# A change to a kernel

A Trainium2 kernel in Tile. Each change is traced through the code before it is run; then its result is given, and at the end why.

## The inputs

From the reference program:

~~~python
D_MODEL = 1024
BATCH = 1
SEQ = 256
DEPTH = 2
HEAD_DIM = 64
MIX_WIDTH = D_MODEL
MOBA_HEADS = 6
MLSTM_HEADS = 4
SWA_Q_HEADS = 6
SWA_KV_HEADS = 2
MOBA_WIDTH = MOBA_HEADS * HEAD_DIM
MLSTM_WIDTH = MLSTM_HEADS * HEAD_DIM
SWA_Q_WIDTH = SWA_Q_HEADS * HEAD_DIM
SWA_KV_WIDTH = SWA_KV_HEADS * HEAD_DIM
MOBA_BLOCK = 256
MOBA_TOPK = 3
MOBA_Q_CHUNK = 64
MLSTM_CHUNK = 64
CONV_WIDTH = 4
SWA_WINDOW = 128
ROPE_THETA = 10000.0
D_FF = 4 * D_MODEL
NORM_EPS = 1e-6
IN_SPLITS = (MOBA_WIDTH, MOBA_WIDTH, MOBA_WIDTH, SWA_Q_WIDTH, SWA_KV_WIDTH, SWA_KV_WIDTH, 2 * MLSTM_WIDTH, MLSTM_WIDTH, MLSTM_WIDTH, MLSTM_HEADS, MLSTM_HEADS)
IN_WIDTH = sum(IN_SPLITS)
kernel_name = 'hybrid_moba_mlstm_swa_block'
_drawn_inputs = setup_inputs
def setup_inputs(seed: int = 0) -> dict:
    key = jax.random.key(seed)
    ks = jax.random.split(key, 17)
    f32 = jnp.float32
    def nrm(k, shape, scale):
        return jax.random.normal(k, shape, f32) * scale
    return {
        'x': nrm(ks[0], (BATCH, SEQ, D_MODEL), 1.0),
        'ln1': 1.0 + nrm(ks[1], (DEPTH, D_MODEL), 0.02),
        'w_in': nrm(ks[2], (DEPTH, D_MODEL, IN_WIDTH), D_MODEL ** -0.5),
        'conv_w': nrm(ks[3], (DEPTH, CONV_WIDTH, 2 * MLSTM_WIDTH), CONV_WIDTH ** -0.5),
        'conv_b': nrm(ks[4], (DEPTH, 2 * MLSTM_WIDTH), 0.02),
        'igate_b': nrm(ks[5], (DEPTH, MLSTM_HEADS), 0.1),
        'fgate_b': jnp.linspace(3.0, 6.0, MLSTM_HEADS, dtype=f32)[None] + nrm(ks[6], (DEPTH, MLSTM_HEADS), 0.1),
        'mlstm_norm': 1.0 + nrm(ks[7], (DEPTH, MLSTM_HEADS, HEAD_DIM), 0.02),
        'moba_q_norm': 1.0 + nrm(ks[8], (DEPTH, HEAD_DIM), 0.02),
        'moba_k_norm': 1.0 + nrm(ks[9], (DEPTH, HEAD_DIM), 0.02),
        'swa_q_norm': 1.0 + nrm(ks[10], (DEPTH, HEAD_DIM), 0.02),
        'swa_k_norm': 1.0 + nrm(ks[11], (DEPTH, HEAD_DIM), 0.02),
        'swa_sinks': nrm(ks[12], (DEPTH, SWA_Q_HEADS), 1.0),
        'w_out': nrm(ks[13], (DEPTH, MIX_WIDTH, D_MODEL), MIX_WIDTH ** -0.5),
        'ln2': 1.0 + nrm(ks[14], (DEPTH, D_MODEL), 0.02),
        'w_up': nrm(ks[15], (DEPTH, D_MODEL, D_FF), D_MODEL ** -0.5),
        'w_down': nrm(ks[16], (DEPTH, D_FF, D_MODEL), D_FF ** -0.5),
    }
def setup_inputs(seed=0):
    import zlib
    import numpy as np
    out = dict(_drawn_inputs(seed))
    spreads = {}
    factors = {'conv_b': 4.236,
     'igate_b': 64.0,
     'mlstm_norm': 4.718,
     'moba_q_norm': 8.0,
     'moba_k_norm': 8.0,
     'swa_q_norm': 8.0,
     'swa_k_norm': 8.0,
     'swa_sinks': 57.353}
    for name, (base, spread) in spreads.items():
        noise = np.random.default_rng([zlib.crc32(name.encode()), seed]).standard_normal(out[name].shape)
        drawn = base * np.exp(spread * noise) if base else spread * noise
        out[name] = __import__('jax').numpy.asarray(drawn.astype(out[name].dtype))
    for name, factor in factors.items():
        out[name] = (out[name] * factor).astype(out[name].dtype)
    return out
~~~

## The kernel

This version passes the check below.

~~~python
import logging
import math
from contextlib import ExitStack
import numpy as np
import concourse.bass as bass
import concourse.tile as tile
from concourse import mybir
from concourse._compat import with_exitstack
F32 = mybir.dt.float32
F32R = mybir.dt.float32r
BF16 = mybir.dt.bfloat16
I32 = mybir.dt.int32
AF = mybir.ActivationFunctionType
OP = mybir.AluOpType
AX = mybir.AxisListType
S = 256
D = 1024
DEPTH = 2
HD = 64
KC = D // 128
W_IN = 2824
FF = 4096
EPS = 1e-6
NEG = -1e30
UNIT = 1040
C_MQ, C_MK, C_MV, C_SQ, C_SK, C_XQK, C_XV = 0, 384, 768, 1152, 1536, 1792, 2304
@with_exitstack
def tile_hybrid_block(ctx: ExitStack, tc: tile.TileContext, x, ln1, w_in, conv_w, conv_b,
                      igate_b, fgate_b, mlstm_norm, moba_q_norm, moba_k_norm, swa_q_norm,
                      swa_k_norm, swa_sinks, w_out, ln2, w_up, w_down, rope, out):
    nc = tc.nc
    V, A, G, T = nc.vector, nc.scalar, nc.gpsimd, nc.tensor
    consts = ctx.enter_context(tc.tile_pool(name="consts", bufs=1))
    wpool = ctx.enter_context(tc.tile_pool(name="wpool", bufs=7))
    work = ctx.enter_context(tc.tile_pool(name="work", bufs=2))
    small = ctx.enter_context(tc.tile_pool(name="small", bufs=4))
    psum = ctx.enter_context(tc.tile_pool(name="psum", bufs=4, space=bass.MemoryType.PSUM))
    A.preload_act_table_set("natural_log_exp_and_others")
    def f32(ap):
        return ap.bitcast(F32)
    def bank(tag):
        return psum.tile([128, 512], F32, name=tag)
    def tmp():
        return work.tile([128, 512], F32, name="tmp", bufs=5)
    def split(hi, lo, src):
        A.activation(hi, src, AF.Copy)
        V.tensor_tensor(lo, src, f32(hi), op=OP.subtract)
    def bcast(src, n):
        return bass.AP(tensor=src.tensor, offset=src.offset, ap=[[0, 128], [1, n]])
    xs = consts.tile([128, 2, D], F32, name="xs")
    xv_ = x[0].rearrange("(b p) c -> p b c", p=128)
    nc.sync.dma_start(xs[:, 0], xv_[:, 0])
    class Unit:
        def __init__(self, src, kc0, nk, cols):
            self.kc0, self.nk, self.cols, self.src = kc0, nk, cols, src
            self.raw = None
        def load(self):
            n = self.nk * self.cols
            r = wpool.tile([128, UNIT], F32, name="raw", bufs=5)
            h = wpool.tile([128, UNIT], F32R, name="whi")
            l = wpool.tile([128, UNIT], F32R, name="wlo")
            shp = dict(k=self.nk)
            nc.sync.dma_start(r[:, :n].rearrange("p (k c) -> p k c", **shp), self.src)
            split(h[:, :n], l[:, :n], r[:, :n])
            self.hi = h[:, :n].rearrange("p (k c) -> p k c", **shp)
            self.lo = l[:, :n].rearrange("p (k c) -> p k c", **shp)
    def w_unit(w, c0, cols, kc0, nk):
        src = w[kc0 * 128:(kc0 + nk) * 128, c0:c0 + cols].rearrange("(k p) c -> p k c", p=128)
        return Unit(src, kc0, nk, cols)
    units = []
    plan = []
    for l in range(DEPTH):
        p = {}
        for key, c0, cols, cuts in (("g", C_XV, 520, 4), ("x", C_XQK, 512, 4),
                                    ("mq", C_MQ, 384, 4), ("mk", C_MK, 384, 4),
                                    ("mv", C_MV, 384, 4), ("sk", C_SK, 256, 2),
                                    ("sq", C_SQ, 384, 4)):
            nk = KC // cuts
            p[key] = [w_unit(w_in[l], c0, cols, i * nk, nk) for i in range(cuts)]
            units += p[key]
        p["o"] = [w_unit(w_out[l], 0, D, i, 1) for i in range(8)]
        units += p["o"]
        for j in range(FF // 512):
            p["up", j] = [w_unit(w_up[l], j * 512, 512, 2 * i, 2) for i in range(4)]
            p["dn", j] = [w_unit(w_down[l][j * 512:(j + 1) * 512], 0, D, i, 1) for i in range(4)]
        units += p["up", 0]
        for j in range(FF // 512):
            if j + 1 < FF // 512:
                units += p["up", j + 1]
            units += p["dn", j]
        plan.append(p)
    AHEAD = 6
    seen = [0]
    def need(us):
        last = max(units.index(u) for u in us)
        while seen[0] < min(len(units), last + 1 + AHEAD):
            units[seen[0]].load()
            seen[0] += 1
    def wk(us, kc):
        for u in us:
            if u.kc0 <= kc < u.kc0 + u.nk:
                return u.hi[:, kc - u.kc0], u.lo[:, kc - u.kc0]
    def load_upto(n):
        while seen[0] < min(len(units), n):
            units[seen[0]].load()
            seen[0] += 1
    g_rows = {}
    def load_g(which, l):
        t = work.tile([128, D], F32, name="grow", bufs=1)
        nc.sync.dma_start(t, bcast((ln1 if which == 1 else ln2)[l], D))
        g_rows[which, l] = t
    load_g(1, 0)
    nc.sync.dma_start(xs[:, 1], xv_[:, 1])
    load_upto(6)
    jp = consts.tile([128, 128], I32, name="jp")
    G.iota(jp, pattern=[[1, 128]], base=0, channel_multiplier=-1)
    ident = consts.tile([128, 128], F32, name="ident")
    V.tensor_scalar(ident, jp, 0.0, None, op0=OP.is_equal)
    identb = consts.tile([128, 128], BF16, name="identb")
    V.tensor_copy(identb, ident)
    eps_t = consts.tile([128, 1], F32, name="eps_t")
    V.memset(eps_t, EPS)
    mask_m = consts.tile([128, 384], BF16, name="mask_m")
    mask_s = consts.tile([128, 384], BF16, name="mask_s")
    mask_t = consts.tile([128, 128], BF16, name="mask_t")
    for m, c, op in ((mask_m, 0, OP.is_gt), (mask_m, 2, OP.is_gt), (mask_s, 0, OP.is_gt),
                     (mask_s, 1, OP.is_le), (mask_s, 2, OP.is_gt), (mask_t, 0, OP.is_lt)):
        V.tensor_scalar(m[:, c * 128:(c + 1) * 128], jp, 0.0, NEG, op0=op, op1=OP.mult)
    V.memset(mask_m[:, 128:256], 0.0)
    ones4 = consts.tile([4, S], F32, name="ones4")
    V.memset(ones4, 1.0)
    sel = consts.tile([36, 4, 128], F32R, name="sel")
    G.memset(f32(sel), 0.0)
    si = tmp().bitcast(I32)[0:36].rearrange("p (h c) -> p h c", h=4)
    G.iota(si, pattern=[[1, 4], [0, 128]], base=0, channel_multiplier=-1)
    V.tensor_scalar(sel[0:4], si[0:4], 0.0, None, op0=OP.is_equal)
    V.tensor_scalar(sel[32:36], si[32:36], -32.0, None, op0=OP.is_equal)
    nmx = consts.tile([36, 384], F32R, name="nmx")
    G.memset(f32(nmx), 0.0)
    rope_t = consts.tile([128, 2, 2, HD], F32, name="rope_t")
    nc.gpsimd.dma_start(rope_t, rope.rearrange("t (b p) c -> p t b c", p=128))
    class Layer:
        pass
    def load_small(l):
        L = Layer()
        q = nc.gpsimd
        gb = small.tile([128, 4, HD], F32, name="gb", bufs=1)
        for i, src in enumerate((moba_q_norm, moba_k_norm, swa_q_norm, swa_k_norm)):
            q.dma_start(gb[:, i], bcast(src[l], HD))
        cwr = small.tile([20, 128], F32, name="cwr", bufs=1)
        q.dma_start(cwr[0:16], conv_w[l].rearrange("t (b c) -> (t b) c", c=128))
        q.dma_start(cwr[16:20], conv_b[l].rearrange("(b c) -> b c", c=128))
        L.bi = small.tile([4, 1], F32, name="bi", bufs=1)
        q.dma_start(L.bi, igate_b[l][:, None])
        L.bf = small.tile([4, 1], F32, name="bf", bufs=1)
        q.dma_start(L.bf, fgate_b[l][:, None])
        L.mn = small.tile([128, 4, HD], F32, name="mn", bufs=1)
        q.dma_start(L.mn.rearrange("p h d -> p (h d)"),
                    bcast(mlstm_norm[l].rearrange("h d -> (h d)"), 256))
        L.sink = small.tile([128, 6], F32, name="sink", bufs=1)
        q.dma_start(L.sink, bcast(swa_sinks[l], 6))
        L.nsink = small.tile([128, 6], F32, name="nsink", bufs=1)
        G.tensor_scalar(L.nsink, L.sink, -1.0, None, op0=OP.mult)
        L.cg = small.tile([128, 4, 2, HD], F32, name="cg", bufs=1)
        L.sg = small.tile([128, 4, 2, HD], F32, name="sg", bufs=1)
        for i in range(4):
            for b in range(2):
                G.tensor_tensor(L.cg[:, i, b], rope_t[:, 0, b], gb[:, i], op=OP.mult)
                G.tensor_tensor(L.sg[:, i, b, 0:32], rope_t[:, 1, b, 0:32], gb[:, i, 32:64],
                                op=OP.mult)
                G.tensor_tensor(L.sg[:, i, b, 32:64], rope_t[:, 1, b, 32:64], gb[:, i, 0:32],
                                op=OP.mult)
        L.cwr = cwr
        return L
    def rsqrt(v, n, scale, post=1.0):
        w = small.tile([128, n], F32, name=f"rs_w{n}")
        V.tensor_scalar(w, v, scale, EPS, op0=OP.mult, op1=OP.add)
        y = small.tile([128, n], F32, name=f"rs_y{n}")
        A.activation(y, w, AF.Ln)
        A.activation(y, y, AF.Exp, scale=-0.5)
        t = small.tile([128, n], F32, name=f"rs_t{n}")
        V.tensor_tensor(t, y, y, op=OP.mult)
        V.tensor_tensor(t, t, w, op=OP.mult)
        V.tensor_scalar(t, t, -0.5 * post, 1.5 * post, op0=OP.mult, op1=OP.add)
        V.tensor_tensor(t, t, y, op=OP.mult)
        return t
    def norm_to_T(tb, which, l, hT, lT):
        g = g_rows[which, l]
        ss = small.tile([128, 2], F32, name="ss")
        for i in range(2):
            c = slice(i * 512, (i + 1) * 512)
            A.activation(tmp(), xs[:, tb, c], AF.Square, accum_out=ss[:, i:i + 1])
        s1 = small.tile([128, 1], F32, name="s1")
        V.tensor_tensor(s1, ss[:, 0:1], ss[:, 1:2], op=OP.add)
        r = rsqrt(s1, 1, 1.0 / D)
        for i in range(2):
            c = slice(i * 512, (i + 1) * 512)
            hn = tmp()
            V.scalar_tensor_tensor(hn, xs[:, tb, c], r, g[:, c], op0=OP.mult, op1=OP.mult)
            ps = bank("sm")
            for k in range(4):
                T.transpose(ps[:, k * 128:(k + 1) * 128], hn[:, k * 128:(k + 1) * 128], ident)
            pv = ps.rearrange("p (k c) -> p k c", k=4)
            ks = slice(i * 4, i * 4 + 4)
            ts = slice(tb * 128, tb * 128 + 128)
            split(hT[:, ks, ts], lT[:, ks, ts], pv)
    def three(ps, pairs, start=True, stop=True):
        n = len(pairs)
        for i, ((sh, sl), (mh, ml)) in enumerate(pairs):
            T.matmul(ps, sh, mh, start=start and i == 0, stop=False)
            T.matmul(ps, sh, ml, start=False, stop=False)
            T.matmul(ps, sl, mh, start=False, stop=stop and i == n - 1)
    def rope_norm(ps, nh, tb, L, gi, post, perm=None):
        n = nh * HD
        pv = ps.rearrange("p (h d) -> p h d", d=HD)
        sq = work.tile([128, 384], F32, name="rn_sq")
        A.activation(sq[:, :n], ps, AF.Square)
        ssq = small.tile([128, 6], F32, name="rn_ss")
        V.tensor_reduce(ssq[:, :nh], sq[:, :n].rearrange("p (h d) -> p h d", d=HD), AX.X, OP.add)
        r = rsqrt(ssq[:, :nh], nh, 1.0 / HD, post)
        qh = work.tile([128, 6, HD], F32, name="rn_q")[:, :nh]
        V.tensor_tensor(qh, pv, r[:, :, None].to_broadcast([128, nh, HD]), op=OP.mult)
        qs = work.tile([128, 6, HD], F32, name="rn_s")[:, :nh]
        for o, i in ((0, 32), (32, 0)):
            V.tensor_tensor(qs[:, :, o:o + 32], qh[:, :, i:i + 32],
                            L.sg[:, gi, tb, None, o:o + 32].to_broadcast([128, nh, 32]), op=OP.mult)
        V.tensor_tensor(qh, qh, L.cg[:, gi, tb, None, :].to_broadcast([128, nh, HD]), op=OP.mult)
        V.tensor_tensor(qh, qh, qs, op=OP.add)
        return qh.rearrange("p h d -> p (h d)")
    def to_T(src, n, dst):
        ps = bank("sm")
        for c in range(n):
            T.transpose(ps[:, c * 128:(c + 1) * 128], src[:, c * 128:(c + 1) * 128], ident)
        return ps
    def attention(qT, kT, vv, heads, mask, ys, sink=None, nsink=None):
        yps = None
        for h, qc, kc, base, kv in heads:
            b = slice(base, base + 64)
            ps = bank("sm")
            T.matmul(ps[:, 0:384], identb, mask, start=True, stop=False)
            T.matmul(ps[:, 0:128], qT[b, qc, 0:128], kT[b, kc, 0:128], start=False, stop=False)
            T.matmul(ps[:, 128:384], qT[b, qc, 128:256], kT[b, kc, 0:256], start=False, stop=True)
            nm = small.tile([128, 2], F32, name="at_nm")
            sm = small.tile([128, 2], F32, name="at_sm")
            p = work.tile([128, 384], F32, name="at_p", bufs=4)
            cuts = (slice(0, 128), slice(128, 384))
            for i, c in enumerate(cuts):
                V.tensor_reduce(nm[:, i:i + 1], ps[:, c], AX.X, OP.max, negate=True)
            if sink is not None:
                V.tensor_tensor(nm, nm, nsink[:, h:h + 1].to_broadcast([128, 2]), op=OP.min)
            for i, c in enumerate(cuts):
                A.activation(p[:, c], ps[:, c], AF.Exp, bias=nm[:, i:i + 1],
                             accum_out=sm[:, i:i + 1])
            if sink is not None:
                es = small.tile([128, 2], F32, name="at_es")
                A.activation(es, nm, AF.Exp, bias=sink[:, h:h + 1])
                V.tensor_tensor(sm, sm, es, op=OP.add)
            V.reciprocal(sm, sm)
            for i, c in enumerate(cuts):
                V.tensor_scalar(p[:, c], p[:, c], sm[:, i:i + 1], None, op0=OP.mult)
            pt = to_T(p, 3, None)
            pT = work.tile([128, 384], F32, name="at_pt", bufs=3)
            A.activation(pT, pt[:, 0:384], AF.Copy)
            if h % 2 == 0:
                yps = bank("sm")
            o = yps[(h % 2) * 64:(h % 2) * 64 + 64]
            d = slice(kv * HD, kv * HD + HD)
            T.matmul(o[:, 0:128], vv[0][:, d], pT[:, 0:128], start=True, stop=True)
            T.matmul(o[:, 128:256], vv[0][:, d], pT[:, 128:256], start=True, stop=False)
            T.matmul(o[:, 128:256], vv[1][:, d], pT[:, 256:384], start=False, stop=True)
            if h % 2 == 1:
                hi, lo = ys(h // 2)
                split(hi, lo, yps[:, 0:256])
    lay = load_small(0)
    for l in range(DEPTH):
        p = plan[l]
        L = lay
        hT = work.tile([128, KC, S], F32R, name="hT", bufs=1)
        lT = work.tile([128, KC, S], F32R, name="lT", bufs=1)
        def tok(kc, tb):
            ts = slice(tb * 128, tb * 128 + 128)
            return hT[:, kc, ts], lT[:, kc, ts]
        def proj(us, tb, c0, n, ps, view=None):
            pairs = []
            for kc in range(KC):
                h, lo = wk(us, kc)
                h, lo = h[:, c0:c0 + n], lo[:, c0:c0 + n]
                if view:
                    h, lo = view(h), view(lo)
                pairs.append((tok(kc, tb), (h, lo)))
            three(ps, pairs)
        yh = [None] * 4
        yl = [None] * 4
        def ytile(c):
            if yh[c // 2] is None:
                yh[c // 2] = work.tile([128, 2, S], F32R, name="fh", bufs=5)
                yl[c // 2] = work.tile([128, 2, S], F32R, name="fl", bufs=5)
            return yh[c // 2][:, c % 2], yl[c // 2][:, c % 2]
        norm_to_T(0, 1, l, hT, lT)
        need(p["g"])
        pg = {}
        for tb in range(2):
            if tb == 1:
                norm_to_T(1, 1, l, hT, lT)
            for i, (c0, n) in enumerate(((256, 264), (0, 256))):
                pg[tb, i] = bank("acc")
                proj(p["g"], tb, c0, n, pg[tb, i][:, :n])
        load_g(2, l)
        cw = small.tile([128, 20], F32, name="cw", bufs=1)
        cps = bank("sm")
        T.transpose(cps[:, 0:20], L.cwr, ident[0:20, 0:20])
        V.tensor_copy(cw, cps[:, 0:20])
        sig, vaug = [], []
        gps = bank("sm")
        for tb in range(2):
            gt = small.tile([128, 8], F32, name="gt")
            V.tensor_copy(gt, pg[tb, 0][:, 256:264])
            for i in range(2):
                c = i * 256 + tb * 128
                T.transpose(gps[0:4, c:c + 128], gt[:, i * 4:i * 4 + 4], ident)
            sg = work.tile([128, 256], F32, name="sig")
            A.activation(sg, pg[tb, 0][:, 0:256], AF.Exp, scale=-1.0)
            V.tensor_scalar(sg, sg, 1.0, None, op0=OP.add)
            V.reciprocal(sg, sg)
            sig.append(sg)
            va = work.tile([128, 4, 65], F32, name="vaug")
            G.memset(va[:, :, 64:65], 1.0)
            A.activation(va[:, :, 0:64], pg[tb, 1][:, 0:256].rearrange("p (h d) -> p h d", d=HD),
                         AF.Copy)
            vaug.append(va)
        def row(name):
            return work.tile([4, S], F32, name=name, bufs=1)
        fx, na, Bc, Gs, Ms = (row(n) for n in ("fx", "na", "Bc", "Gs", "Ms"))
        V.tensor_scalar(fx, gps[0:4, 256:512], L.bf, None, op0=OP.add)
        V.scalar_tensor_tensor(na, fx, -1.0, fx, op0=OP.mult, op1=OP.min)
        A.activation(na, na, AF.Exp)
        A.activation(na, na, AF.Ln, bias=1.0)
        V.scalar_tensor_tensor(fx, fx, 0.0, na, op0=OP.min, op1=OP.subtract)
        V.tensor_tensor_scan(Bc, ones4, fx, 0.0, OP.mult, OP.add)
        V.scalar_tensor_tensor(Gs, gps[0:4, 0:256], L.bi, Bc, op0=OP.add, op1=OP.subtract)
        V.tensor_tensor_scan(Ms, Gs, Gs, 0.0, OP.max, OP.max)
        V.tensor_scalar(nmx[0:4, 0:256], Ms, -1.0, None, op0=OP.mult)
        V.scalar_tensor_tensor(nmx[32:36, 0:256], Ms, -1.0, f32(nmx[0:4, 0:256]),
                               op0=OP.mult, op1=OP.subtract)
        V.tensor_copy(nmx[:, 256:384], f32(nmx[:, 128:256]))
        V.scalar_tensor_tensor(Bc, Bc, -1.0, Ms, op0=OP.mult, op1=OP.subtract)
        gcp = bank("sm")
        for tb in range(2):
            ts = slice(tb * 128, tb * 128 + 128)
            T.transpose(gcp[:, tb * 4:tb * 4 + 4], Gs[:, ts], ident[0:4, 0:4])
            T.transpose(gcp[:, 8 + tb * 4:12 + tb * 4], Bc[:, ts], ident[0:4, 0:4])
        gcol = small.tile([128, 2, 4], F32, name="gcol", bufs=1)
        ecol = small.tile([128, 2, 4], F32, name="ecol", bufs=1)
        V.tensor_copy(gcol.rearrange("p a b -> p (a b)"), gcp[:, 0:8])
        A.activation(ecol.rearrange("p a b -> p (a b)"), gcp[:, 8:16], AF.Exp)
        need(p["x"])
        lqk = work.tile([128, 4, S], F32, name="lqk", bufs=1)
        for half in range(2):
            ps = bank("acc")
            for i in range(2):
                cb = half * 2 + i
                pairs = []
                for kc in range(KC):
                    h, lo = wk(p["x"], kc)
                    cs = slice(cb * 128, cb * 128 + 128)
                    pairs.append(((h[:, cs], lo[:, cs]), (hT[:, kc], lT[:, kc])))
                three(ps[:, i * 256:(i + 1) * 256], pairs)
            z = tmp().rearrange("p (a b) -> p a b", a=2)
            for i in range(2):
                cb = half * 2 + i
                pc = ps[:, i * 256:(i + 1) * 256]
                V.tensor_scalar(z[:, i], pc, cw[:, 12 + cb:13 + cb], cw[:, 16 + cb:17 + cb],
                                op0=OP.mult, op1=OP.add)
                for j in range(1, 4):
                    V.scalar_tensor_tensor(z[:, i, j:], pc[:, :S - j],
                                           cw[:, (3 - j) * 4 + cb:(3 - j) * 4 + cb + 1], z[:, i, j:],
                                           op0=OP.mult, op1=OP.add)
            e = tmp().rearrange("p (a b) -> p a b", a=2)
            A.activation(e, z, AF.Exp, scale=-1.0)
            V.tensor_scalar(e, e, 1.0, None, op0=OP.add)
            V.reciprocal(e, e)
            V.tensor_tensor(lqk[:, half * 2:half * 2 + 2], z, e, op=OP.mult)
        nps = [bank("sm") for _ in range(2)]
        for h in range(4):
            b = slice((h % 2) * 64, (h % 2) * 64 + 64)
            qT, kT = lqk[b, h // 2], lqk[b, 2 + h // 2]
            wps = bank("sm")
            T.matmul(wps[:, 0:384], sel[:, h], nmx, start=True, stop=False)
            T.matmul(wps[:, 0:128], identb, mask_t, start=False, stop=False)
            T.matmul(wps[:, 256:384], identb, mask_t, start=False, stop=True)
            w = work.tile([128, 384], F32, name="at_p", bufs=4)
            A.activation(w[:, 0:256], wps[:, 0:256], AF.Exp, bias=gcol[:, 0, h:h + 1])
            A.activation(w[:, 256:384], wps[:, 256:384], AF.Exp, bias=gcol[:, 1, h:h + 1])
            sps = bank("sm")
            T.matmul(sps[:, 0:256], kT[:, 0:128], qT[:, 0:256], start=True, stop=True)
            T.matmul(sps[:, 256:384], kT[:, 128:256], qT[:, 128:256], start=True, stop=True)
            V.scalar_tensor_tensor(w, sps[:, 0:384], HD ** -0.5, w, op0=OP.mult, op1=OP.mult)
            d = slice(h * 65, h * 65 + 65)
            T.matmul(nps[0][:, d], w[:, 0:128], vaug[0][:, h], start=True, stop=True)
            T.matmul(nps[1][:, d], w[:, 128:256], vaug[0][:, h], start=True, stop=False)
            T.matmul(nps[1][:, d], w[:, 256:384], vaug[1][:, h], start=False, stop=True)
        for tb in range(2):
            nv = nps[tb][:, 0:260].rearrange("p (h d) -> p h d", d=65)
            dn = small.tile([128, 4, 1], F32, name="ml_d")
            V.tensor_copy(dn, nv[:, :, 64:65])
            V.scalar_tensor_tensor(dn, dn, -1.0, dn, op0=OP.mult, op1=OP.max)
            V.tensor_tensor(dn, dn, ecol[:, tb, :, None], op=OP.max)
            V.reciprocal(dn, dn)
            hh = work.tile([128, 4, HD], F32, name="ml_h")
            V.tensor_tensor(hh, nv[:, :, 0:64], dn.to_broadcast([128, 4, HD]), op=OP.mult)
            V.tensor_tensor(hh, hh, sig[tb].rearrange("p (h d) -> p h d", d=HD), op=OP.mult)
            sq = work.tile([128, 384], F32, name="rn_sq")
            sqv = sq[:, :256].rearrange("p (h d) -> p h d", d=HD)
            A.activation(sqv, hh, AF.Square)
            ssq = small.tile([128, 6], F32, name="rn_ss")
            V.tensor_reduce(ssq[:, 0:4], sqv, AX.X, OP.add)
            r = rsqrt(ssq[:, 0:4], 4, 1.0 / HD)
            V.tensor_tensor(hh, hh, r[:, :, None].to_broadcast([128, 4, HD]), op=OP.mult)
            V.tensor_tensor(hh, hh, L.mn, op=OP.mult)
            ps = to_T(hh.rearrange("p h d -> p (h d)"), 2, None)
            for c in range(2):
                hi, lo = ytile(3 + c)
                ts = slice(tb * 128, tb * 128 + 128)
                split(hi[:, ts], lo[:, ts], ps[:, c * 128:(c + 1) * 128])
        def qk_part(key, gi, post, name):
            need(p[key])
            dst = work.tile([128, 3, S], F32, name=name, bufs=1)
            for tb in range(2):
                ps = bank("acc")
                view = None
                o = ps[:, 0:384]
                if key == "sq":
                    view = lambda a: a.rearrange("p (k g d) -> p g k d", k=2, g=3)
                    o = o.rearrange("p (g k d) -> p g k d", k=2, g=3)
                proj(p[key], tb, 0, 384, o, view)
                r = rope_norm(ps[:, 0:384], 6, tb, L, gi, post)
                t = to_T(r, 3, None)
                A.activation(dst[:, :, tb * 128:(tb + 1) * 128],
                             t[:, 0:384].rearrange("p (c t) -> p c t", c=3), AF.Copy)
            return dst
        mqT = qk_part("mq", 0, HD ** -0.5, "mqT")
        mkT = qk_part("mk", 1, 1.0, "mkT")
        need(p["mv"])
        mv = []
        for tb in range(2):
            ps = bank("acc")
            proj(p["mv"], tb, 0, 384, ps[:, 0:384])
            v = work.tile([128, 384], F32, name="mv")
            A.activation(v, ps[:, 0:384], AF.Copy)
            mv.append(v)
        attention(mqT, mkT, mv, [(h, h // 2, h // 2, (h % 2) * 64, h) for h in range(6)],
                  mask_m, lambda i: ytile(i))
        need(p["sk"])
        skT = work.tile([128, 1, S], F32, name="skT", bufs=1)
        sv = []
        sqT = qk_part("sq", 2, HD ** -0.5, "sqT")
        for tb in range(2):
            ps = bank("acc")
            proj(p["sk"], tb, 0, 256, ps[:, 0:256])
            v = work.tile([128, 128], F32, name="sv")
            A.activation(v, ps[:, 128:256], AF.Copy)
            sv.append(v)
            r = rope_norm(ps[:, 0:128], 2, tb, L, 3, 1.0)
            t = to_T(r, 1, None)
            A.activation(skT[:, 0, tb * 128:(tb + 1) * 128], t[:, 0:128], AF.Copy)
        attention(sqT, skT, sv, [(h, h % 3, 0, (h // 3) * 64, h // 3) for h in range(6)],
                  mask_s, lambda i: ytile(5 + i), L.sink, L.nsink)
        h2 = work.tile([128, KC, S], F32R, name="hT", bufs=1)
        l2 = work.tile([128, KC, S], F32R, name="lT", bufs=1)
        need(p["o"])
        order = [3, 4, 0, 1, 2, 5, 6, 7]
        for tb in range(2):
            po = [bank("acc") for _ in range(2)]
            ts = slice(tb * 128, tb * 128 + 128)
            for n in range(2):
                cs = slice(n * 512, n * 512 + 512)
                pairs = []
                for kc in order:
                    h, lo = wk(p["o"], kc)
                    yhi, ylo = ytile(kc)
                    pairs.append(((yhi[:, ts], ylo[:, ts]), (h[:, cs], lo[:, cs])))
                three(po[n], pairs)
                V.tensor_tensor(xs[:, tb, cs], xs[:, tb, cs], po[n], op=OP.add)
            norm_to_T(tb, 2, l, h2, l2)
        if l + 1 < DEPTH:
            load_g(1, l + 1)
            lay = load_small(l + 1)
        rT = {}
        def square(ps, hi, lo):
            r = tmp()
            A.activation(r, ps, AF.Relu)
            V.tensor_tensor(r, r, r, op=OP.mult)
            split(hi, lo, r)
        def up(j):
            need(p["up", j])
            for q in range(2):
                hi = work.tile([128, 2, S], F32R, name="fh", bufs=5)
                lo = work.tile([128, 2, S], F32R, name="fl", bufs=5)
                rT[j, q] = hi, lo
                ps = bank("sm")
                for i in range(2):
                    cs = slice((q * 2 + i) * 128, (q * 2 + i) * 128 + 128)
                    pairs = []
                    for kc in range(KC):
                        wh, wl = wk(p["up", j], kc)
                        pairs.append(((wh[:, cs], wl[:, cs]), (h2[:, kc], l2[:, kc])))
                    three(ps[:, i * 256:(i + 1) * 256], pairs)
                square(ps, hi.rearrange("p a b -> p (a b)"), lo.rearrange("p a b -> p (a b)"))
        pd = {}
        def down(j, tb):
            need(p["dn", j])
            ts = slice(tb * 128, tb * 128 + 128)
            for n in range(2):
                cs = slice(n * 512, n * 512 + 512)
                if (tb, n) not in pd:
                    pd[tb, n] = bank("acc")
                pairs = []
                for f in range(4):
                    wh, wl = wk(p["dn", j], f)
                    hi, lo = rT[j, f // 2]
                    pairs.append(((hi[:, f % 2, ts], lo[:, f % 2, ts]), (wh[:, cs], wl[:, cs])))
                three(pd[tb, n], pairs, start=j == 0, stop=j == NJ - 1)
        def finish(tb):
            for n in range(2):
                cs = slice(n * 512, n * 512 + 512)
                V.tensor_tensor(xs[:, tb, cs], xs[:, tb, cs], pd[tb, n], op=OP.add)
                if l == DEPTH - 1:
                    nc.sync.dma_start(out[0, tb * 128:(tb + 1) * 128, cs], xs[:, tb, cs])
        NJ = FF // 512
        up(0)
        for j in range(NJ):
            if j + 1 < NJ:
                up(j + 1)
            for tb in range(2):
                down(j, tb)
                if j == NJ - 1:
                    finish(tb)
_INS = ["x", "ln1", "w_in", "conv_w", "conv_b", "igate_b", "fgate_b", "mlstm_norm", "moba_q_norm",
        "moba_k_norm", "swa_q_norm", "swa_k_norm", "swa_sinks", "w_out", "ln2", "w_up", "w_down"]
def _rope():
    f = np.float32
    inv = f(10000.0) ** (-np.arange(0, HD, 2, dtype=f) / f(HD))
    ang = np.arange(S, dtype=f)[:, None] * inv[None, :].astype(f)
    c, s = np.cos(ang).astype(f), np.sin(ang).astype(f)
    return np.stack([np.concatenate([c, c], 1), np.concatenate([-s, s], 1)])
def kernel(**inputs):
    import concourse.bacc as _bacc
    from concourse.bass_utils import run_bass_kernel_spmd as _run
    nc = _bacc.Bacc("TRN2", target_bir_lowering=False, num_devices=1)
    arrays, args = {}, []
    given = {n: np.ascontiguousarray(inputs[n]) for n in _INS}
    given["rope"] = _rope()
    for name, a in given.items():
        arrays[f"in_{name}_dram"] = a
        args.append(nc.dram_tensor(f"in_{name}_dram", a.shape, mybir.dt.from_np(a.dtype),
                                   kind="ExternalInput").ap())
    args.append(nc.dram_tensor("out_0_dram", (1, S, D), F32, kind="ExternalOutput").ap())
    with tile.TileContext(nc, schedule_with_timeline_sim=True) as tc:
        tile_hybrid_block(tc, *args)
    r = _run(nc, [arrays], core_ids=[0])
    return r.results[0]["out_0_dram"]
~~~

## The check

Each version is built for the chip and then run in the instruction-level simulator with its race detector on. The run must end, and the outputs must be finite and agree with the reference within bounds. A version can fail by a data race, a semaphore race, a deadlock, NaN or inf, wrong values, a read of memory that it has not written, or a refusal by the build. The simulator fills memory that was never written with NaN and refuses most reads of bytes that still belong to an earlier tile. Tile gives a tile its slot at its first write; tiles of one tag take their slots in the order in which the code first writes them, while other ready work may be reordered; a deadlock over slots is found when the kernel is built. The race detector takes semaphore waits and drains, with what follows from them, as order. Queue order serves between TensorE's matmuls and transposes, except in the row-tile case below; on another engine it does not order a compute instruction's write after an earlier compute instruction's read, whatever the distance. It also counts as data races, when nothing orders them, two engines on one PSUM bank and 32-partition quadrant, reads included; two matmuls from different row tiles of one tiling mode into one bank and quadrant; and two Pool instructions in which different Q7 cores both read or both write the same 16 partitions, the cores being counted from each operand's start partition. A wait on an engine's compute instruction covers its earlier compute instructions. Most reads of SBUF or PSUM bytes last written under another tensor's name are refused, padding included.

## Change 1, to the kernel above

~~~diff
--- before.py
+++ after.py
@@ -34,12 +34,12 @@
     wpool = ctx.enter_context(tc.tile_pool(name="wpool", bufs=7))
     work = ctx.enter_context(tc.tile_pool(name="work", bufs=2))
     small = ctx.enter_context(tc.tile_pool(name="small", bufs=4))
-    psum = ctx.enter_context(tc.tile_pool(name="psum", bufs=4, space=bass.MemoryType.PSUM))
+    psum = ctx.enter_context(tc.tile_pool(name="psum", bufs=8, space=bass.MemoryType.PSUM))
     A.preload_act_table_set("natural_log_exp_and_others")
     def f32(ap):
         return ap.bitcast(F32)
     def bank(tag):
-        return psum.tile([128, 512], F32, name=tag)
+        return psum.tile([128, 512], F32, name="ps")
     def tmp():
         return work.tile([128, 512], F32, name="tmp", bufs=5)
     def split(hi, lo, src):
@@ -67,6 +67,8 @@
     def w_unit(w, c0, cols, kc0, nk):
         src = w[kc0 * 128:(kc0 + nk) * 128, c0:c0 + cols].rearrange("(k p) c -> p k c", p=128)
         return Unit(src, kc0, nk, cols)
+    O_ORDER = [3, 4, 0, 1, 2, 5, 6, 7]
+    O_LAST = 3
     units = []
     plan = []
     for l in range(DEPTH):
@@ -78,7 +80,7 @@
             nk = KC // cuts
             p[key] = [w_unit(w_in[l], c0, cols, i * nk, nk) for i in range(cuts)]
             units += p[key]
-        p["o"] = [w_unit(w_out[l], 0, D, i, 1) for i in range(8)]
+        p["o"] = [w_unit(w_out[l], 0, D, i, 1) for i in O_ORDER]
         units += p["o"]
         for j in range(FF // 512):
             p["up", j] = [w_unit(w_up[l], j * 512, 512, 2 * i, 2) for i in range(4)]
@@ -90,15 +92,14 @@
             units += p["dn", j]
         plan.append(p)
     AHEAD = 6
+    DEEP = 2
     seen = [0]
-    def need(us):
-        last = max(units.index(u) for u in us)
-        while seen[0] < min(len(units), last + 1 + AHEAD):
-            units[seen[0]].load()
-            seen[0] += 1
+    def need(u):
+        load_upto(units.index(u) + 1 + AHEAD)
     def wk(us, kc):
         for u in us:
             if u.kc0 <= kc < u.kc0 + u.nk:
+                need(u)
                 return u.hi[:, kc - u.kc0], u.lo[:, kc - u.kc0]
     def load_upto(n):
         while seen[0] < min(len(units), n):
@@ -184,6 +185,10 @@
         V.tensor_scalar(t, t, -0.5 * post, 1.5 * post, op0=OP.mult, op1=OP.add)
         V.tensor_tensor(t, t, y, op=OP.mult)
         return t
+    def sigmoid(o, v):
+        A.activation(o, v, AF.Exp, scale=-1.0)
+        A.activation(o, o, AF.Ln, bias=1.0)
+        A.activation(o, o, AF.Exp, scale=-1.0)
     def norm_to_T(tb, which, l, hT, lT):
         g = g_rows[which, l]
         ss = small.tile([128, 2], F32, name="ss")
@@ -233,8 +238,9 @@
             T.transpose(ps[:, c * 128:(c + 1) * 128], src[:, c * 128:(c + 1) * 128], ident)
         return ps
     def attention(qT, kT, vv, heads, mask, ys, sink=None, nsink=None):
-        yps = None
-        for h, qc, kc, base, kv in heads:
+        cuts = (slice(0, 128), slice(128, 384))
+        y = {}
+        def scores(h, qc, kc, base, kv):
             b = slice(base, base + 64)
             ps = bank("sm")
             T.matmul(ps[:, 0:384], identb, mask, start=True, stop=False)
@@ -243,7 +249,6 @@
             nm = small.tile([128, 2], F32, name="at_nm")
             sm = small.tile([128, 2], F32, name="at_sm")
             p = work.tile([128, 384], F32, name="at_p", bufs=4)
-            cuts = (slice(0, 128), slice(128, 384))
             for i, c in enumerate(cuts):
                 V.tensor_reduce(nm[:, i:i + 1], ps[:, c], AX.X, OP.max, negate=True)
             if sink is not None:
@@ -258,19 +263,27 @@
             V.reciprocal(sm, sm)
             for i, c in enumerate(cuts):
                 V.tensor_scalar(p[:, c], p[:, c], sm[:, i:i + 1], None, op0=OP.mult)
+            return p
+        def values(p, h, qc, kc, base, kv):
             pt = to_T(p, 3, None)
             pT = work.tile([128, 384], F32, name="at_pt", bufs=3)
             A.activation(pT, pt[:, 0:384], AF.Copy)
             if h % 2 == 0:
-                yps = bank("sm")
-            o = yps[(h % 2) * 64:(h % 2) * 64 + 64]
+                y[h // 2] = bank("sm")
+            o = y[h // 2][(h % 2) * 64:(h % 2) * 64 + 64]
             d = slice(kv * HD, kv * HD + HD)
             T.matmul(o[:, 0:128], vv[0][:, d], pT[:, 0:128], start=True, stop=True)
             T.matmul(o[:, 128:256], vv[0][:, d], pT[:, 128:256], start=True, stop=False)
             T.matmul(o[:, 128:256], vv[1][:, d], pT[:, 256:384], start=False, stop=True)
             if h % 2 == 1:
                 hi, lo = ys(h // 2)
-                split(hi, lo, yps[:, 0:256])
+                split(hi, lo, y[h // 2][:, 0:256])
+        ps = {}
+        for n in range(len(heads) + DEEP):
+            if n < len(heads):
+                ps[n] = scores(*heads[n])
+            if n >= DEEP:
+                values(ps.pop(n - DEEP), *heads[n - DEEP])
     lay = load_small(0)
     for l in range(DEPTH):
         p = plan[l]
@@ -297,7 +310,6 @@
                 yl[c // 2] = work.tile([128, 2, S], F32R, name="fl", bufs=5)
             return yh[c // 2][:, c % 2], yl[c // 2][:, c % 2]
         norm_to_T(0, 1, l, hT, lT)
-        need(p["g"])
         pg = {}
         for tb in range(2):
             if tb == 1:
@@ -319,9 +331,8 @@
                 c = i * 256 + tb * 128
                 T.transpose(gps[0:4, c:c + 128], gt[:, i * 4:i * 4 + 4], ident)
             sg = work.tile([128, 256], F32, name="sig")
-            A.activation(sg, pg[tb, 0][:, 0:256], AF.Exp, scale=-1.0)
-            V.tensor_scalar(sg, sg, 1.0, None, op0=OP.add)
-            V.reciprocal(sg, sg)
+            V.tensor_scalar(sg, pg[tb, 0][:, 0:256], -80.0, None, op0=OP.max)
+            sigmoid(sg, sg)
             sig.append(sg)
             va = work.tile([128, 4, 65], F32, name="vaug")
             G.memset(va[:, :, 64:65], 1.0)
@@ -353,7 +364,6 @@
         ecol = small.tile([128, 2, 4], F32, name="ecol", bufs=1)
         V.tensor_copy(gcol.rearrange("p a b -> p (a b)"), gcp[:, 0:8])
         A.activation(ecol.rearrange("p a b -> p (a b)"), gcp[:, 8:16], AF.Exp)
-        need(p["x"])
         lqk = work.tile([128, 4, S], F32, name="lqk", bufs=1)
         for half in range(2):
             ps = bank("acc")
@@ -376,9 +386,8 @@
                                            cw[:, (3 - j) * 4 + cb:(3 - j) * 4 + cb + 1], z[:, i, j:],
                                            op0=OP.mult, op1=OP.add)
             e = tmp().rearrange("p (a b) -> p a b", a=2)
-            A.activation(e, z, AF.Exp, scale=-1.0)
-            V.tensor_scalar(e, e, 1.0, None, op0=OP.add)
-            V.reciprocal(e, e)
+            V.tensor_scalar(e, z, -80.0, None, op0=OP.max)
+            sigmoid(e, e)
             V.tensor_tensor(lqk[:, half * 2:half * 2 + 2], z, e, op=OP.mult)
         nps = [bank("sm") for _ in range(2)]
         for h in range(4):
@@ -423,7 +432,6 @@
                 ts = slice(tb * 128, tb * 128 + 128)
                 split(hi[:, ts], lo[:, ts], ps[:, c * 128:(c + 1) * 128])
         def qk_part(key, gi, post, name):
-            need(p[key])
             dst = work.tile([128, 3, S], F32, name=name, bufs=1)
             for tb in range(2):
                 ps = bank("acc")
@@ -440,7 +448,6 @@
             return dst
         mqT = qk_part("mq", 0, HD ** -0.5, "mqT")
         mkT = qk_part("mk", 1, 1.0, "mkT")
-        need(p["mv"])
         mv = []
         for tb in range(2):
             ps = bank("acc")
@@ -450,7 +457,6 @@
             mv.append(v)
         attention(mqT, mkT, mv, [(h, h // 2, h // 2, (h % 2) * 64, h) for h in range(6)],
                   mask_m, lambda i: ytile(i))
-        need(p["sk"])
         skT = work.tile([128, 1, S], F32, name="skT", bufs=1)
         sv = []
         sqT = qk_part("sq", 2, HD ** -0.5, "sqT")
@@ -467,20 +473,24 @@
                   mask_s, lambda i: ytile(5 + i), L.sink, L.nsink)
         h2 = work.tile([128, KC, S], F32R, name="hT", bufs=1)
         l2 = work.tile([128, KC, S], F32R, name="lT", bufs=1)
-        need(p["o"])
-        order = [3, 4, 0, 1, 2, 5, 6, 7]
-        for tb in range(2):
-            po = [bank("acc") for _ in range(2)]
+        po = [[bank("acc") for _ in range(2)] for _ in range(2)]
+        def mix(kcs, tb, start, stop):
             ts = slice(tb * 128, tb * 128 + 128)
+            for i, kc in enumerate(kcs):
+                h, lo = wk(p["o"], kc)
+                yhi, ylo = ytile(kc)
+                for n in range(2):
+                    cs = slice(n * 512, n * 512 + 512)
+                    three(po[tb][n], [((yhi[:, ts], ylo[:, ts]), (h[:, cs], lo[:, cs]))],
+                          start=start and i == 0, stop=stop and i == len(kcs) - 1)
+        for kc in O_ORDER[:-O_LAST]:
+            for tb in range(2):
+                mix([kc], tb, kc == O_ORDER[0], False)
+        for tb in range(2):
+            mix(O_ORDER[-O_LAST:], tb, False, True)
             for n in range(2):
                 cs = slice(n * 512, n * 512 + 512)
-                pairs = []
-                for kc in order:
-                    h, lo = wk(p["o"], kc)
-                    yhi, ylo = ytile(kc)
-                    pairs.append(((yhi[:, ts], ylo[:, ts]), (h[:, cs], lo[:, cs])))
-                three(po[n], pairs)
-                V.tensor_tensor(xs[:, tb, cs], xs[:, tb, cs], po[n], op=OP.add)
+                V.tensor_tensor(xs[:, tb, cs], xs[:, tb, cs], po[tb][n], op=OP.add)
             norm_to_T(tb, 2, l, h2, l2)
         if l + 1 < DEPTH:
             load_g(1, l + 1)
@@ -492,7 +502,6 @@
             V.tensor_tensor(r, r, r, op=OP.mult)
             split(hi, lo, r)
         def up(j):
-            need(p["up", j])
             for q in range(2):
                 hi = work.tile([128, 2, S], F32R, name="fh", bufs=5)
                 lo = work.tile([128, 2, S], F32R, name="fl", bufs=5)
@@ -508,7 +517,6 @@
                 square(ps, hi.rearrange("p a b -> p (a b)"), lo.rearrange("p a b -> p (a b)"))
         pd = {}
         def down(j, tb):
-            need(p["dn", j])
             ts = slice(tb * 128, tb * 128 + 128)
             for n in range(2):
                 cs = slice(n * 512, n * 512 + 512)
~~~

### Trace

1. The hunks, in order.
 - `psum` gets `bufs=8`, and `bank` uses the one name `"ps"`. The tags `sm` and `acc` (4 slots each) become one tag of 8.
 - `O_ORDER` and `O_LAST` are added; `p["o"]` units are built in `O_ORDER`.
 - `need` takes one unit and calls `load_upto`; `wk` calls `need(u)`. `DEEP = 2` is added and the group-wide `need(...)` calls go.
 - `sigmoid` (Exp, Ln, Exp) replaces Exp, add, reciprocal for `sg` and `e`, behind a clamp at -80.
 - `attention` is split into `scores` and `values`, with `values` two heads behind.
 - The output projection becomes `mix`, with four banks `po[tb][n]` open at once.

2. PSUM space. One tile is 512 fp32 = 2048 bytes per partition, which is one bank. 8 × 2048 = 16384 bytes, the whole 16 KiB. The earlier 4 + 4 gave the same sum, so the build has room.

3. Can one tag of 8 lock up? First writes follow code order, so the live tiles are counted in that order.
 - Gate part: `pg` holds 4 and a norm bank makes 5. Later `cps` and then `gps` stand beside the four `pg`, at most 6. Both are read before `gcp` is needed.
 - mLSTM: `nps` is requested early but first written after `wps` and `sps` of head 0. The live set is `nps[0]`, `nps[1]` and one of `wps`, `sps`: 3.
 - Mix: 4 `po` plus one norm bank is 5.
 - MLP: 4 `pd` plus one `up` bank is 5; `up(0)` and `up(1)` come before the first `pd` write.
 The count never reaches 9, so some earlier tile can always finish before the next slot is needed.

4. Attention by hand. n=0, 1: `scores(0)`, `scores(1)`. n=2: `scores(2)`, `values(0)`: `pt0`, then `y[0]` is written. n=3: `scores(3)`, `values(1)`, which ends with `split(hi, lo, y[h // 2][:, 0:256])` and frees `y[0]`. A middle trip, n=4: `scores(4)`, `values(2)` opens `y[1]`. Last, n=7: only `values(5)` closes `y[2]`. Each score bank has its last reader, an Exp, inside `scores`.
 Is `at_p` with 4 buffers enough? At n=2 p0, p1, p2 exist, and p0 is last read by `to_T` in `values(0)` before p3 is made. Three live tiles fit 4. `at_nm`, `at_sm` and `at_es` end within `scores`, so four of each suffice. `ps.pop(n - DEEP)` pairs with `heads[n - DEEP]`, and the five-element tuples match the parameters.

5. Could the interleaving of heads break the accumulate bits? Even heads write partitions 0-63 of `y`, odd heads 64-127. The Trainium skill's PSUM page puts the clear of a first matmul at the bank × the written quadrants, so the odd head's `start=True` leaves quadrants 0-1 alone. Within a head, `o[:, 0:128]` is complete before `o[:, 128:256]` starts; the clear touches bits, not data. The score matmuls of heads at base 0 and base 64 go to separate live banks. When a bank comes round again, its new writer waits for the V and A readers, which had waited on the earlier matmuls; two row tiles cannot meet there.

6. Engine pairs on one bank. `split` of `y` is an ACT read followed by a V subtract that needs `f32(hi)`, so the two are ordered. The clamp `V.tensor_scalar(sg, pg[tb, 0][:, 0:256], -80.0, None, op0=OP.max)` is a VectorE read of PSUM on the queue that also writes `gt`. VectorE may read PSUM, and the output is SBUF fp32. `pg[tb, 1]` is another bank, read by ACT. For the accesses Tile sees within one bank, it generates the waits.

7. Unit loading. Is each unit written before it is read? `wk` calls `need(u)`, so `load_upto(index + 7)` sets `u.hi` first. Start: `load_upto(6)` gives units 0-5. The first `proj` on `g` builds all pairs first: kc=0 asks for 7, kc=2 for 8, kc=4 for 9, kc=6 for 10. That is 10 requests on 7 slots before the first matmul is traced. Does this close a cycle? Unit 7 waits for one of units 0-6, and the `g` matmuls need only units 0-3, already in slots. They do not depend on unit 7, so they run and free units 0-3. The old `need(p["g"])` asked for the same 10 (last 3, +1, +6).

8. Places where units are used out of index order. Let sk0 have index a. Then sk = a, a+1 and sq = a+2..a+5. sq runs first and holds sk0 and sk1: 6 slots, leaving one for o's first unit. sq3 at a+5 needs at most a slot from a-2, an `mv` unit already finished in code. Loads of a+7 to a+12 wait on sq or sk, whose matmuls never read them. `Unit` has no equality method, so `units.index(u)` is by identity.
 For `up` and `dn` the unit order is up0, up1, dn0, up2, dn1, ..., which is the order of use; each group holds 4 of 7 slots. At the tail the `min(len(units), n)` limit stops the loads.

9. Output projection. `Unit.kc0` is the value from `O_ORDER`, and `wk` looks up by `kc0`, so weight rows and `ytile(kc)` agree. Trips: kc=3, both tb, `start=True`; kc=4, 0, 1, 2 with start False and stop False; then 5, 6, 7 for tb=0, where only 7 has stop; the norm; and 5, 6, 7 for tb=1. Each `po` bank receives exactly one `start` and all 8 kc × 3 products in its own bank. Units 5, 6, 7 are held over the norm of tb=0, three of 7 slots, and tb=1 needs nothing newer. All y tiles are written before: 3 and 4 by mLSTM, 0-2 by MoBA, 5-7 by the window part; four `fh` and four `fl` of 5 each.

10. `h2` shares tag `hT` with one buffer. Its first write is in `norm_to_T(0, 2, ...)`. The previous holder's last readers are the `sk` projections, already in code. `mix` reads only y and weights. No wait turns back on itself.

11. `sigmoid` values. exp(-ln(1 + exp(-v))) equals 1/(1 + exp(-v)). At the clamp, exp(80) is about 5.5e34, under the fp32 limit. `Ln` with `bias=1.0` and in-place activations already occur in `na` and `rsqrt`, and the preloaded set holds Exp and Ln. Do the inputs reach the clamp? With unit-scale normalised rows and `w_in` at D^-0.5, gate inputs are about N(0,1); `conv_b` is scaled to about 0.085, so z stays of order one. The Trainium skill gives no usable range for Ln, but these arguments sit near 1 to 100. `e` is first written by the clamp and then read, with z kept in its own `tmp`; two of five buffers are used.

12. Numerical reach. The large q and k norms make logits steep, so a change in layer 0's gates is magnified in layer 1. The three-step sigmoid carries errors likely similar in size to the reciprocal form, and there is no discrete choice with one block of 256. A miss of the bound is possible but not indicated.

13. Weighing. No certain fault was met. The riskiest new access is the single eight-slot PSUM tag under interleaved heads and four open `po` banks; at most six are live in code order, and each is freed by lines such as `split(hi, lo, y[h // 2][:, 0:256])`. The next risk is a cycle over weight slots, closed by `load_upto(units.index(u) + 1 + AHEAD)` loading in index order while the blocked loads feed only later matmuls. The forecast is that the version passes, with a small remainder for a slot deadlock or the sigmoid's precision.

Verdict before the run: it passes the check (chance of passing: 90 in 100).

### Result

The version passed the check.

## Why change 1 passed

A near version deadlocked:

~~~text
DeadlockException: Deadlock detected!
Tile grow_1836 (needed by I-1837, InstDMACopy from kernel.py::109) is waiting for a slot of tag 'grow' (without tag= or offset=, a tile's tag is its name) of pool 'work' (bufs=1); all of that tag's slots are held by grow_382.
Tile whi_1623 (needed by I-1626, InstActivation from kernel.py::46) is waiting for a slot of tag 'whi' (without tag= or offset=, a tile's tag is its name) of pool 'wpool' (bufs=7); all of that tag's slots are held by whi_1201, whi_1207, whi_1213, whi_1219, whi_1225, whi_1231, whi_1617.
[cut]
~~~

From that version to this one:

~~~diff
--- before.py
+++ after.py
@@ -68,4 +68,6 @@
         src = w[kc0 * 128:(kc0 + nk) * 128, c0:c0 + cols].rearrange("(k p) c -> p k c", p=128)
         return Unit(src, kc0, nk, cols)
+    O_ORDER = [3, 4, 0, 1, 2, 5, 6, 7]
+    O_LAST = 3
     units = []
     plan = []
@@ -79,5 +81,5 @@
             p[key] = [w_unit(w_in[l], c0, cols, i * nk, nk) for i in range(cuts)]
             units += p[key]
-        p["o"] = [w_unit(w_out[l], 0, D, i, 1) for i in range(8)]
+        p["o"] = [w_unit(w_out[l], 0, D, i, 1) for i in O_ORDER]
         units += p["o"]
         for j in range(FF // 512):
@@ -472,17 +474,22 @@
         h2 = work.tile([128, KC, S], F32R, name="hT", bufs=1)
         l2 = work.tile([128, KC, S], F32R, name="lT", bufs=1)
-        order = [3, 4, 0, 1, 2, 5, 6, 7]
-        for tb in range(2):
-            po = [bank("acc") for _ in range(2)]
+        po = [[bank("acc") for _ in range(2)] for _ in range(2)]
+        def mix(kcs, tb, start, stop):
             ts = slice(tb * 128, tb * 128 + 128)
+            for i, kc in enumerate(kcs):
+                h, lo = wk(p["o"], kc)
+                yhi, ylo = ytile(kc)
+                for n in range(2):
+                    cs = slice(n * 512, n * 512 + 512)
+                    three(po[tb][n], [((yhi[:, ts], ylo[:, ts]), (h[:, cs], lo[:, cs]))],
+                          start=start and i == 0, stop=stop and i == len(kcs) - 1)
+        for kc in O_ORDER[:-O_LAST]:
+            for tb in range(2):
+                mix([kc], tb, kc == O_ORDER[0], False)
+        for tb in range(2):
+            mix(O_ORDER[-O_LAST:], tb, False, True)
             for n in range(2):
                 cs = slice(n * 512, n * 512 + 512)
-                pairs = []
-                for kc in order:
-                    h, lo = wk(p["o"], kc)
-                    yhi, ylo = ytile(kc)
-                    pairs.append(((yhi[:, ts], ylo[:, ts]), (h[:, cs], lo[:, cs])))
-                three(po[n], pairs)
-                V.tensor_tensor(xs[:, tb, cs], xs[:, tb, cs], po[n], op=OP.add)
+                V.tensor_tensor(xs[:, tb, cs], xs[:, tb, cs], po[tb][n], op=OP.add)
             norm_to_T(tb, 2, l, h2, l2)
         if l + 1 < DEPTH:
~~~

The easiest place to break is the output projection. It uses eight `w_out` units, while `whi` has `bufs=7`, so the last unit needs a slot that another `p["o"]` unit gives up. The loop `for kc in O_ORDER[:-O_LAST]:` with its inner `for tb in range(2):` finishes units 3, 4, 0, 1, 2 for both token halves before any norm. Only 5, 6, 7 stay held for tb=1, and nothing newer is needed.

The near version read all eight units for tb=0, called `norm_to_T(0, ...)`, and read them again for tb=1. By the load order the seven holders are likely o0 to o5 (`whi_1201` to `whi_1231`) and o6 (`whi_1617`), with o7 waiting as `whi_1623`. Releasing any needs tb=1's matmuls. Their `po` banks share the one tag with the norm's transpose banks, which the code writes first, and that norm needs o7. The `grow` wait is likely downstream: `grow_382` still awaits its norms.

The rule comes from the stated check: tiles of one tag are first written in code order. The original kernel had the same eight-on-seven reads, but `acc` and `sm` were separate tags. Four `acc` slots let tb=1's matmuls run before the norm and free o0.

On a chip. No chip run of this version is shown, and a pass in the simulator leaves that open.

The trace in hindsight. The forecast was right. Step 9 decided it with "three of 7 slots", though it never counted eight units against seven slots. Step 3 is false in "so some earlier tile can always finish": a live count under 9 does not exclude a cycle through another tag, as the near version shows. Its "4 `po` plus one norm bank is 5" is also wrong: both tb=0 adds precede that norm, leaving 2 `po` plus one norm bank, 3. So is its "`pg` holds 4 and a norm bank makes 5": `norm_to_T(1, 1, l, hT, lT)` comes before the two tb=1 `pg` banks, so in code order 2 `pg` stand beside one norm bank, 3, and then 4 `pg` alone. Step 13's "closed by" `load_upto(units.index(u) + 1 + AHEAD)` is false: the near version loaded in index order too and deadlocked; the `mix` order closes it. The pass settles the slot doubts and, for the tested inputs, step 12's precision guess.

To carry over. When PSUM tags are merged, recheck each loop that reads more weight units than there are slots: a later pass that must release a unit may now come, in first-write order, behind a tile that waits for the unit still unloaded.
